# A change to a kernel

A Trainium2 kernel in raw Bass. Each change is traced through the code before it is run; then its result is given, and at the end why.

## The inputs

From the reference program:

~~~python
D_MODEL = 1024
BATCH = 1
SEQ = 128
DEPTH = 4
DEC_BATCH = 1
DEC_SEQ = 128
PAST_LEN = 128
GRID_W = 64
N_MIXERS = 3
N_POOL_LAYERS = (DEPTH + 2) // 3
N_ATTN_LAYERS = (DEPTH + 1) // 3
N_FOURIER_LAYERS = DEPTH // 3
POOL_WINDOWS = (2, 4, 8, 16)
POOL_GROUPS = 4
POOL_CH = D_MODEL // POOL_GROUPS
HEAD_DIM = 64
N_HEADS = D_MODEL // HEAD_DIM
WIN_ROWS = 8
WIN_COLS = 16
FOURIER_GROUPS = 4
N_EXPERTS = 16
N_EXPERT_GROUPS = 4
EXPERTS_PER_GROUP = N_EXPERTS // N_EXPERT_GROUPS
TOP_K = 2
D_EXPERT = 512
EPS = 1e-6
ATTN_SCALE = HEAD_DIM ** -0.5
kernel_name = 'hybrid_pool_natten_fourier_moe_dit_step'
_drawn_inputs = setup_inputs
def setup_inputs(seed: int = 0) -> dict:
    key = jax.random.key(seed)
    kk = jax.random.split(key, 24)
    D = D_MODEL
    def nrm(k, shape, s):
        return jax.random.normal(k, shape, jnp.float32) * s
    return {
        'x_prompt': nrm(kk[0], (BATCH, SEQ, D), 1.0),
        'x_sample': nrm(kk[1], (DEC_BATCH, DEC_SEQ, D), 1.0),
        'cache_k': nrm(kk[2], (DEC_BATCH, N_ATTN_LAYERS, PAST_LEN, N_HEADS, HEAD_DIM), 1.0),
        'cache_v': nrm(kk[3], (DEC_BATCH, N_ATTN_LAYERS, PAST_LEN, N_HEADS, HEAD_DIM), 1.0),
        'c': nrm(kk[4], (DEC_BATCH, D), 1.0),
        'c_ctx': nrm(kk[5], (D,), 1.0),
        'ada_w': nrm(kk[6], (DEPTH, D, 6 * D), 0.5 * D ** -0.5),
        'ada_b': nrm(kk[7], (DEPTH, 6 * D), 0.01),
        'norm1_g': 1.0 + nrm(kk[8], (DEPTH, D), 0.1),
        'norm2_g': 1.0 + nrm(kk[9], (DEPTH, D), 0.1),
        'pool_w': nrm(kk[10], (N_POOL_LAYERS, POOL_GROUPS, POOL_CH, POOL_CH), POOL_CH ** -0.5),
        'pool_scale': 1.0 + nrm(kk[11], (N_POOL_LAYERS, D), 0.1),
        'attn_wqkv': nrm(kk[12], (N_ATTN_LAYERS, D, 3 * D), D ** -0.5),
        'attn_wo': nrm(kk[13], (N_ATTN_LAYERS, D, D), D ** -0.5),
        'attn_rpb': nrm(kk[14], (N_ATTN_LAYERS, N_HEADS, 2 * WIN_ROWS - 1, 2 * WIN_COLS - 1), 0.1),
        'fourier_w': nrm(kk[15], (N_FOURIER_LAYERS, D, D), D ** -0.5),
        'router_w': nrm(kk[16], (D, N_EXPERTS), D ** -0.5),
        'router_b': nrm(kk[17], (N_EXPERTS,), 0.01),
        'moe_w_gate': nrm(kk[18], (DEPTH, N_EXPERTS, D, D_EXPERT), D ** -0.5),
        'moe_w_up': nrm(kk[19], (DEPTH, N_EXPERTS, D, D_EXPERT), D ** -0.5),
        'moe_w_down': nrm(kk[20], (DEPTH, N_EXPERTS, D_EXPERT, D), D_EXPERT ** -0.5),
        'final_norm_g': 1.0 + nrm(kk[21], (D,), 0.1),
    }
def setup_inputs(seed=0):
    import zlib
    import numpy as np
    out = dict(_drawn_inputs(seed))
    spreads = {}
    factors = {}
    for name, (base, spread) in spreads.items():
        noise = np.random.default_rng([zlib.crc32(name.encode()), seed]).standard_normal(out[name].shape)
        drawn = base * np.exp(spread * noise) if base else spread * noise
        out[name] = __import__('jax').numpy.asarray(drawn.astype(out[name].dtype))
    for name, factor in factors.items():
        out[name] = (out[name] * factor).astype(out[name].dtype)
    return out
~~~

## The kernel

This version passes the check below. Parts that the changes do not touch are left out, as marked.

~~~python
from contextlib import ExitStack
import numpy as np
import concourse.bass as bass
from concourse import mybir
F32 = mybir.dt.float32
F32R = mybir.dt.float32r
I32 = mybir.dt.int32
ALU = mybir.AluOpType
ACT = mybir.ActivationFunctionType
AX_X = mybir.AxisListType.X
P = 128
D = 1024
DB = D // P
SEQ = 128
NSEQ = 2
T = NSEQ * SEQ
DEPTH = 4
# ... lines 18 to 20 left out
E = 16
GROUP = 4
NG = E // GROUP
# ... lines 24 to 32 left out
KINDS = [l % 3 for l in range(DEPTH)]
HALF = D // 2
RING = 12
UNIT = 2048
THIRDS = 3
# ... lines 38 to 50 left out
FILLS = {1: (3, [4, 5, 8, 8]), 2: (9, [0, 1, 5, 5]), 3: (11, [0, 1, 3, 4])}
GROUP_UNITS = [
    (kind, e, h)
    for block, e in (("gu", 0), ("gu", 1), ("dn", 0), ("gu", 2), ("gu", 3), ("dn", 1), ("dn", 2), ("dn", 3))
    for kind, h in ([("gate", 0), ("up", 0), ("gate", 1), ("up", 1)] if block == "gu" else [("dn", 0), ("dn", 1)])
]
# ... lines 57 to 66 stand in the diff
    return 16 * sum(1 for of in SIDES[:l + 1] if side in of.values())
UNIT_AT, EXPERTS_AT, FIRST_OF_LAYER = {}, [], []
_n = 0
for _l in range(DEPTH):
    FIRST_OF_LAYER.append(_n)
    for _u in BEFORE_EXPERTS[_l]:
        UNIT_AT[_u] = _n
        _n += 1
    EXPERTS_AT.append(_n)
    _n += LAYER_UNITS
# ... lines 77 to 91 stand in the diff
DOWN_BANKS = [B_G, B_Y]
ACTS = 3
GATES_W = 2 * GROUP
TURNED_W = SEQ + GATES_W
HT_BANKS = [[0, 1, 2, B_ACC + 2], [B_ACC, B_ACC + 1, B_ACC + 2, B_ACC + 3]]
POOL_BANKS = [B_ACC + 3, B_ACC + 2, B_ACC, B_ACC + 1]
B_PART, B_LOG, TOKEN_BANKS = 0, B_Y, [B_ACC, B_ACC + 1, B_ACC + 2, B_T]
GATE_BANKS = [[(0, 1, 2, 2), (0, 1, 1, 1)], [(0, 1, 6, 7), (0, 1, 2, 7)], [(0, 1, 2, 3), (0, 1, 2, 7)], [(0, 1, 2, 2), (0, 1, 1, 1)]]
SQUARES = [2, 8, 3, 4, 3, 4, 3, 8, 3]
SQUARES_BY = [sum(SQUARES[:n + 1]) for n in range(2 * DEPTH + 1)]
PIECES = [1, 4, 2, 2, 2, 2, 2, 4, 2]
TURNED_BEFORE = [n - (n > 4) for n in range(2 * DEPTH)]
GROWN_BY = {3 * l + c: 2 * l + c for l in range(DEPTH) for c in (1, 2)}
C_IDENT, C_TRI, C_ONES, C_IOTA, C_SEL = 0, 128, 256, 384, 512
C_LIMITS, C_BEFORE, C_THRESH, C_PARTS, C_END = 1024, 1027, 1043, 1083, 1099
VALS = NSEQ * NG + NSEQ
def host_constants():
    i = np.arange(P)
    base = np.zeros((P, C_END), np.float32)
# ... lines 111 to 121 left out
    j = np.arange(GROUP)
    base[:, C_BEFORE:C_BEFORE + 16] = (j[None, :] < j[:, None]).reshape(1, 16)
    base[:, C_THRESH:C_THRESH + 4 * VALS] = np.concatenate([np.tile(j - 1, NSEQ * NG), np.tile(j - 2, NSEQ)])[None, :]
    base[:, C_PARTS:C_PARTS + E] = i[:, None] % 32 == np.arange(E)[None, :]
    pool = np.zeros((P, 4, P), np.float32)
    for g, win in enumerate((2, 4, 8, 16)):
# ... lines 128 to 138 left out
    half = SEQ // 2
    wn = 2 * np.pi * np.outer(i, i) / SEQ
    four[:, 0:half + 1] = np.cos(wn[:, 0:half + 1]) / np.sqrt(SEQ)
    four[:, half + 1:SEQ] = -np.sin(wn[:, 1:half]) / np.sqrt(SEQ)
# ... lines 143 to 147 left out
def landed(at, l, base):
    return base * 32 + (16 * (at // RING + 1) - 128 * l)
def used(u, l, base):
    return base * NU + (u + 1 - LAYER_UNITS * l)
def build(nc, x_prompt, x_sample, cache_k, cache_v, c, c_ctx, ada_w, ada_b, norm1_g, norm2_g, pool_w,
# ... lines 153 to 156 left out
    with ctx:
        def sb(name, shape, dt=F32, stack=ctx):
            return stack.enter_context(nc.sbuf_tensor(name, shape, dt))
        def sem(name):
            return ctx.enter_context(nc.semaphore(name))
        x = sb("x", [P, NSEQ, D])
        ring = sb("ring", [P, RING, UNIT])
        const = sb("const", [P, C_END])
        mods = sb("mods", [P, DEPTH, 6 * DB, NSEQ])
        amul = sb("amul", [P, DEPTH, 2, DB, NSEQ])
# ... lines 167 to 174 left out
        g2x = sb("g2x", [P, NSEQ, HALF])
        grow = sb("grow", [P, 2, 512])
        rows = sb("rows", [P, 512])
# ... lines 178 to 184 left out
        posx = sb("posx", [P, MAX_ROUNDS * NG + 1, NSEQ, GROUP])
        gx = sb("gx", [P, NG, NSEQ, GROUP])
        rounds = sb("rounds", [P, DEPTH], I32)
        r_sc = sb("r_sc", [P, NSEQ, E])
        r_val = sb("r_val", [P, VALS, GROUP])
        r_ge = sb("r_ge", [P, VALS, 16])
        r_by = sb("r_by", [P, 2, VALS, GROUP])
        r_pair = r_by[:, :, :, :].rearrange("p i n e -> p (i n e)")[:, 0:NSEQ * NG * 6].rearrange("p (n i) -> p n i", i=6)
        mstat = r_ge[:, 0:2, 0:12].rearrange("p a (i n) -> p a i n", i=3)
        r_top = sb("r_top", [P, VALS, GROUP])
# ... lines 195 to 197 left out
        r_pm = sb("r_pm", [P, NSEQ, NG, GROUP])
        r_cnt = sb("r_cnt", [P, 8])
        gslot = sb("gslot", [P, GROUP])
        spare = sb("spare", [P, UNIT])
        gpair = sb("gpair", [P, GROUP, 2])
        idg = sb("idg", [P, NSEQ, TURNED_W], F32R)
        ident = const[:, C_IDENT:C_IDENT + P]
# ... lines 205 to 208 left out
        before = const[:, C_BEFORE:C_BEFORE + 16]
        thresh = const[:, C_THRESH:C_THRESH + 4 * VALS].rearrange("p (n e) -> p n e", e=GROUP)
        parts = const[:, C_PARTS:C_PARTS + E]
        cond = vecs[:, 0:16]
        with ExitStack() as moe:
            hT = sb("hT", [P, DB, T], F32, moe)
            xh = sb("xh", [P, NSEQ, D], F32, moe)
            h_hi = sb("h_hi", [P, NSEQ, D], F32R, moe)
            h_lo = sb("h_lo", [P, NSEQ, D], F32R, moe)
            xg = sb("xg", [P, DB, GROUP, SLOTS], F32, moe)
            onehot = sb("onehot", [P, NSEQ, GROUP, P], F32R, moe)
            onehotT = sb("onehotT", [P, GROUP * NSEQ, TURNED_W], F32R, moe)
# ... lines 221 to 223 left out
        with ExitStack() as moe2:
            sb("moe2_hT", [P, DB, T], F32, moe2)
            y_hi = sb("y_hi", [P, NSEQ, HALF], F32R, moe2)
            y_lo = sb("y_lo", [P, NSEQ, HALF], F32R, moe2)
# ... lines 228 to 257 left out
        with ExitStack() as sd:
            sb("sd_before", [P, 11 * D], F32, sd)
            turned_side = sb("turned_side", [P, UNIT], F32, sd)
        with ExitStack() as bh:
            sb("bh_experts", [P, 13 * D + 64], F32, bh)
# ... lines 263 to 269 stand in the diff
            fsum = sb("fsum", [P, DB, T], F32, fr)
            fsine = sb("fsine", [P, 4, 2 * NSEQ, SEQ // 2], F32, fr)
            sb("fr_more", [P, D], F32, fr)
            fT = sb("fT", [P, DB, T], F32, fr)
            sb("fr_experts", [P, 3 * D + 64], F32, fr)
            kfour = sb("kfour", [P, P + 1024], F32, fr)
        psr = {0: psr_first, DEPTH - 1: grow[:, (DEPTH - 1) % 2, :]}
        part_sums = xh[:, 0, 0:T]
        oT = [o_first[:, b, :] if b < 4 else hT[:, b, :] for b in range(DB)]
        knew = ck
        ps = ctx.enter_context(nc.psum_tensor("ps", [P, 8, 512], F32))
        bias_dram = nc.dram_tensor("bias_rows", [3, P, HEADS], F32, kind="Internal").ap()
# ... lines 282 to 285 left out
        s_vt = sem("s_vt")
        s_vecs = sem("s_vecs")
        s_cact = sem("s_cact")
        s_slot = [sem(f"s_slot{k}") for k in range(RING)]
        s_side = {side: sem(f"s_side_{side}") for side in sides}
# ... lines 291 to 296 stand in the diff
        s_begun = sem("s_begun")
        s_adat = sem("s_adat")
        s_mod = sem("s_mod")
        s_grow = sem("s_grow")
        s_bc1 = sem("s_bc1")
# ... lines 302 to 350 left out
        s_lg = sem("s_lg")
        s_sig = sem("s_sig")
        s_tok = sem("s_tok")
# ... lines 354 to 363 left out
        s_yf = sem("s_yf")
        s_yh = sem("s_yh")
# ... lines 366 to 386 left out
        SUM_BANKS = [0, 1, 2, B_ACC + 2]
        SPECTRUM_BANKS = [4, 5, 7, 6]
        COS, SIN = SEQ // 2 + 1, SEQ // 2 - 1
        SINES_AT = 2 * NSEQ * COS
# ... lines 391 to 394 left out
        def _(sp):
            def load(at, src):
                sp.dma_start(ring[:, at % RING, :], src).then_inc(s_slot[at % RING], 16)
            def load_wide(at, src):
                sp.dma_start(ring[:, at % RING, :].rearrange("p (b n) -> p b n", n=512), src).then_inc(s_slot[at % RING], 16)
            def room(at, l, base):
                if at >= RING:
                    sp.wait_ge(s_used, used(USE_OF[at - RING], l, base))
            def before_experts(l, base):
                for n, (kind, a, b) in enumerate(BEFORE_EXPERTS[l]):
                    at = place(FIRST_OF_LAYER[l] + n, l)
                    room(at, l, base)
                    if kind == "ada":
                        t = a % THIRDS
                        load(at, ada_w[a // THIRDS, b * P:(b + 1) * P, t * UNIT:(t + 1) * UNIT])
                    elif kind == "pool":
                        sp.dma_start(ring[:, at % RING, :].rearrange("p (g b d) -> p g b d", g=4, b=2),
                                     pool_w[a].rearrange("g (b p) d -> p g b d", p=P)).then_inc(s_slot[at % RING], 16)
                    else:
                        w = {"qkv": attn_wqkv, "wo": attn_wo, "four": fourier_w}[kind][0]
                        load_wide(at, w.rearrange("(b p) n -> p b n", p=P)[:, 4 * b:4 * b + 4, a * 512:(a + 1) * 512])
# ... lines 416 to 443 stand in the diff
                for v, (kind, e, h) in enumerate(GROUP_UNITS):
# ... lines 445 to 457 stand in the diff
                    with sp.Fori(NG, n * NG) as k:
                        group(l, base, k)
                base = sp.snap(base + n * NG)
            for s in range(NSEQ):
                for r in range(2):
                    sp.wait_ge(s_yo, 2 * s + r + 1)
                    cols = slice(r * HALF, (r + 1) * HALF)
                    sp.dma_start((y_prompt, y_sample)[s][0][:, cols], x[:, s, cols]).then_inc(s_out, 16)
            sp.wait_ge(s_out, 64)
        @block.gpsimd
        def _(pool):
# ... lines 469 to 521 left out
            pool.wait_ge(s_behind, DEPTH - 1)
            pool.dma_start(gain[:, :], final_norm_g.partition_broadcast(P)).then_inc(s_kc, 16)
        @block.scalar
        def _(ac):
# ... lines 526 to 539 left out
            def normed_rows(n, src):
                ac.wait_ge(s_ms, n + 1)
                nc.scalar.activation(rt[:, :], ms[:, :], ACT.Sqrt).then_inc(s_rt, 1)
                if n == 2 * DEPTH:
                    return
                ac.wait_ge(s_rs, n + 1)
                for r in range(2):
                    nc.scalar.activation(xh[:, 0, r * HALF:(r + 1) * HALF], src[r], ACT.Copy, scale=rs[:, 0:1]).then_inc(s_xha, 1)
            X_ROWS = [x[:, 0, r * HALF:(r + 1) * HALF] for r in range(2)]
            SUMS = [ps[:, B_ACC + r, :] for r in range(2)]
            def squares_of_sums(l, base):
                ac.wait_ge(s_cmb, base * 4)
                for r in range(2):
                    square(SUMS[r], 0, r, r * HALF, HALF)
                ac.wait_ge(s_xd, 2 * l - 1)
                square(x[:, 1, 0:HALF], 1, 0, 0, HALF)
# ... lines 556 to 558 left out
            def modulated(l, which, n):
                ac.wait_ge(s_mod, 3 * l + (1 if which == 0 else 3))
                for j in (0, 2):
                    ac.wait_ge(s_hp, 4 * TURNED_BEFORE[n] + j + 1)
                    for b in (2 * j, 2 * j + 1):
                        for s in range(NSEQ):
                            at = (b % 2) * T + s * SEQ
                            ins = nc.scalar.activation(hT[:, b, s * SEQ:(s + 1) * SEQ], ps[:, HT_BANKS[n % 2][j], at:at + SEQ],
# ... lines 567 to 569 left out
            def first_gate_rows(l, s):
                for j in range(2):
                    ac.wait_ge(s_bc1, 4 * l + 2 * s + j + 1)
                    nc.scalar.activation(gb[:, s, j * HALF:(j + 1) * HALF], ps[:, GATE_BANKS[l][s][j], :],
# ... lines 574 to 596 left out
            def projected(l):
                for i in range(4):
                    ac.wait_ge(s_xr, XR_BEFORE[l] + i + 1)
                    cc, s = i // 2, i % 2
                    square(x[:, s, cc * HALF:(cc + 1) * HALF], s, cc, cc * HALF, HALF)
            def attention(l, base):
                def empty(i, dst):
                    if i in CLOSES:
                        ac.wait_ge(s_used, used(UNIT_AT[("qkv", CLOSES[i], 1)], l, base))
# ... lines 606 to 608 left out
                def blocks(of, b, n):
                    return of[:, b:b + n, :].rearrange("p d t -> p (d t)")
                def exps(hp):
# ... lines 612 to 614 left out
                    for e in range(2):
                        for half, (a, b) in enumerate(((0, P), (P, 3 * P))):
                            nc.scalar.activation(soft[:, hp % 2, e, a:b], ps[:, 6 + e, a:b], ACT.Exp, scale=SCALE,
                                                 bias=mstat[:, hp % 2, 1, 2 * e + half:2 * e + half + 1],
                                                 accum_out=mstat[:, hp % 2, 2, 2 * e + half:2 * e + half + 1]
# ... lines 620 to 664 left out
            def fourier(l):
                for i in range(4):
# ... lines 667 to 670 left out
                    first = bank[:, 0:SINES_AT].rearrange("p (c n) -> p c n", n=COS)
                    for c in range(2 * NSEQ):
                        g, s = 2 * (i // 2) + c // NSEQ, c % NSEQ
                        ends = fT[:, 2 * g + i % 2, s * SEQ:(s + 1) * SEQ].rearrange("p (e n) -> p e n", e=2)[:, :, 0]
                        ins = nc.scalar.activation(ends, first[:, c, 0:COS:COS - 1], ACT.Copy)
# ... lines 676 to 678 left out
            def router(l):
# ... lines 680 to 682 left out
                def high(i):
                    ac.wait_ge(s_tok, 4 * l + i + 1)
# ... lines 685 to 688 left out
                ac.wait_ge(s_lg, l + 1)
# ... lines 690 to 694 left out
            def group(l, it, first):
                it4 = ac.snap(it * 4)
                it8 = ac.snap(it * 8)
                it3 = ac.snap(it * 3)
                for j in range(4):
                    ac.wait_ge(s_ga, it4 + (j + 1))
                    nc.scalar.activation(xg[:, 2 * j:2 * j + 2, :, :].rearrange("p b e s -> p (b e s)"),
                                         ps[:, (B_G, B_T)[j % 2], :], ACT.Copy).then_inc(s_xg, 1)
                def copy_gate_up(e):
                    ac.wait_ge(s_used, used(EXPERTS_AT[l] + AT_IN_GROUP[("up", e, 1)], l, it))
                    nc.scalar.activation(gu[:, :, :], ps[:, B_GU, :].rearrange("p (m j) -> p j m", j=FB),
                                         ACT.Copy).then_inc(s_guc, 1)
                def silu(e):
                    ac.wait_ge(s_turn, it4 + (e + 1))
                    nc.scalar.activation(sg[:, :, :], ps[:, B_T, :].rearrange("p (j c) -> p j c", c=P)[:, :, 0:SLOTS],
                                         ACT.Silu).then_inc(s_silu, 1)
                def high_y(e):
                    if e > 0 or not first:
                        ac.wait_ge(s_cmb, it4 + e)
                    for s in range(NSEQ):
                        ac.wait_ge(s_yf, it8 + (2 * e + s + 1))
                        nc.scalar.activation(y_hi[:, s, :], y[:, s, :], ACT.Copy).then_inc(s_yh, 1)
                copy_gate_up(0)
                for i in range(3):
                    n = min(3, GROUP * NSEQ - 3 * i)
                    ac.wait_ge(s_oht, it3 + (i + 1))
                    nc.scalar.activation(onehotT[:, 3 * i:3 * i + n, :].rearrange("p e t -> p (e t)"),
                                         ps[:, TURNED_BANKS[i], 0:n * TURNED_W], ACT.Copy).then_inc(s_ohs, 1)
                silu(0)
                copy_gate_up(1)
                high_y(0)
                silu(1)
                copy_gate_up(2)
                silu(2)
                copy_gate_up(3)
                silu(3)
                for e in range(1, GROUP):
                    high_y(e)
            base = 0
            for l in range(DEPTH):
# ... lines 735 to 760 left out
                group(l, ac.snap(base + 0), True)
                ac.wait_ge(s_rounds, l + 1)
                n = ac.value_load(rounds[0:1, l:l + 1], min_val=1, max_val=MAX_ROUNDS)
                with ac.Fori(1, n * NG) as k:
                    group(l, ac.snap(base + k), False)
                base = ac.snap(base + n * NG)
                nc.scalar.preload_act_table(ACT.Sqrt)
            squares_of_sums(DEPTH, base)
            normed_rows(2 * DEPTH, None)
        @block.vector
        def _(v):
# ... lines 772 to 778 left out
            v.memset(posx[:, MAX_ROUNDS * NG, :, :], -1.0).then_inc(s_posx, 1)
            for s in range(NSEQ):
                v.tensor_copy(idg[:, s, 0:SEQ], ident).then_inc(s_idg, 1)
            v.memset(grow[:, :, :], 0.0).then_inc(s_y, 2 * GROUP)
# ... lines 783 to 796 left out
            X_ROWS = [x[:, 1, r * HALF:(r + 1) * HALF] for r in range(2)]
            SUMS = [ps[:, B_ACC + 2 + r, :] for r in range(2)]
            def normed_rows():
                for r in range(2):
                    v.tensor_scalar(xh[:, 1, r * HALF:(r + 1) * HALF], X_ROWS[r], rs[:, 1:2], None, ALU.mult).then_inc(s_xhd, 1)
            def new_rows(l, base):
# ... lines 803 to 806 left out
                link(v.scalar_tensor_tensor(xh[:, 1, HALF:D], X_ROWS[1], 1.0, X_ROWS[1], ALU.mult, ALU.mult,
                                            accum_out=ssq[:, 1, 1:2]))
            def modulated(l, which, n):
                v.wait_ge(s_mod, 3 * l + (1 if which == 0 else 3))
                for j in (1, 3):
                    v.wait_ge(s_hp, 4 * TURNED_BEFORE[n] + j + 1)
                    for b in (2 * j, 2 * j + 1):
                        for s in range(NSEQ):
                            at = (b % 2) * T + s * SEQ
                            ins = v.tensor_scalar(hT[:, b, s * SEQ:(s + 1) * SEQ], ps[:, HT_BANKS[n % 2][j], at:at + SEQ],
# ... lines 817 to 819 left out
            def ada_rows(t, l, base):
                v.wait_ge(s_used, used(UNIT_AT[("ada", t, ADA_UNITS - 1)], l, base))
                v.wait_ge(s_adab[t % 2], 64 * (t // 2 + 1))
                v.tensor_tensor(rows[:, :], ps[:, B_ADA, :], adabr[:, t % 2, :], ALU.add).then_inc(s_rows, 1)
                of, cc = t // THIRDS, t % THIRDS
                if cc > 0:
                    v.wait_ge(s_rows, t + 1)
                half = slice(0, 64) if cc == 1 else slice(64, 128)
                if cc == 1 and KINDS[of] == 0:
                    v.wait_ge(s_psr, 32 * (of // 3 + 1))
                    v.tensor_tensor(grow[half, of % 2, :], rows[half, :], psr[of][half, :], ALU.mult).then_inc(s_grow, 1)
                elif cc > 0:
                    v.tensor_copy(grow[half, of % 2, :], rows[half, :]).then_inc(s_grow, 1)
            def ada_begun(t, l, base):
                v.wait_ge(s_used, used(UNIT_AT[("ada", t, 3)], l, base))
# ... lines 835 to 837 left out
            def ada_mods(t):
                of, cc = t // THIRDS, t % THIRDS
                v.wait_ge(s_adat, t + 1)
                ins = v.tensor_copy(mods[:, of, cc * 16:(cc + 1) * 16, :].rearrange("p (j m) s -> p j m s", j=4),
# ... lines 842 to 844 left out
                else:
                    link(ins)
                    which = cc // 2
                    gain = vecs[:, 16 + which * 32 + of * DB:16 + which * 32 + (of + 1) * DB]
                    v.scalar_tensor_tensor(amul[:, of, which, :, :], mods[:, of, (1 + 3 * which) * DB:(2 + 3 * which) * DB, :], 1.0,
# ... lines 850 to 853 left out
            def mixer_pool(l):
# ... lines 855 to 857 left out
                v.wait_ge(s_used, used(UNIT_AT[("pool", j, 0)], l, bases[l]))
# ... lines 859 to 867 left out
            def projected(l, name, done_before, banks):
                for cc in range(2):
                    cols = slice(cc * HALF, (cc + 1) * HALF)
# ... lines 871 to 874 left out
                    v.wait_ge(s_used, used(UNIT_AT[(name, cc, 1)], l, bases[l]))
                    add_piece(ps[:, banks[2 * cc + 1], :], gb[:, 1, cols], x[:, 1, cols])
            def attention(l):
                base = bases[l]
                def empty(i, dst):
                    if i in CLOSES:
                        v.wait_ge(s_used, used(UNIT_AT[("qkv", CLOSES[i], 1)], l, base))
# ... lines 882 to 884 left out
                def blocks(of, b, n):
                    return of[:, b:b + n, :].rearrange("p d t -> p (d t)")
# ... lines 887 to 894 left out
                def normalise(hp):
# ... lines 896 to 898 left out
                    for half, (a, b) in enumerate(((0, P), (P, 3 * P))):
                        r = mstat[:, par, 0, half:4:2].unsqueeze(2).to_broadcast([P, 2, b - a])
# ... lines 901 to 953 left out
            def token_sums(l):
                v.wait_ge(s_mod, 3 * l + 1)
                for j in range(1, 4, 2):
# ... lines 957 to 965 left out
                    first = fsum[:, 2 * j - 2:2 * j + 2, :].rearrange("p b (s n) -> p b s n", s=NSEQ)[:, :, :, 0]
                    v.scalar_tensor_tensor(first, mods[:, l, 2 * j - 2:2 * j + 2, :], SEQ ** 0.5, first, ALU.mult, ALU.add).then_inc(s_f1s, 1)
            def fourier(l):
                def spectrum(i):
                    v.wait_ge(s_f2a, 2 * i + 2)
                    blocks = fT[:, 4 * (i // 2) + i % 2:4 * (i // 2) + i % 2 + 3, :]
                    of = ps[:, SPECTRUM_BANKS[i], 0:SINES_AT].rearrange("p (c n) -> p c n", n=COS)
# ... lines 973 to 993 left out
            def router(l):
# ... lines 995 to 1020 left out
                best = r_top[:, NSEQ * NG:VALS, :].rearrange("p s g -> p (s g)")
                v.tensor_tensor(mask.rearrange("p s (g e) -> p (s g) e", e=GROUP), r_top[:, 0:NSEQ * NG, :],
                                best.unsqueeze(2).to_broadcast([P, NSEQ * NG, GROUP]), ALU.mult).then_inc(s_mask, 1)
# ... lines 1024 to 1031 left out
                def places(r):
                    return v.tensor_scalar(posx[:, r * NG:(r + 1) * NG, :, :], pm.rearrange("p s g e -> p g s e"),
                                           -1.0 - SLOTS * r, None, ALU.add)
                link(places(0))
            def after_first_places(l):
# ... lines 1037 to 1040 left out
                for s in range(NSEQ):
                    ins = v.tensor_scalar(gx[:, :, s, :], r_w[:, s, :].rearrange("p (g e) -> p g e", g=NG),
                                          r_den[:, s:s + 1], None, ALU.mult)
                link(ins)
            def rounds_of(l):
                pm = r_pm[:, :, :, :]
                for r in range(1, MAX_ROUNDS):
                    v.tensor_scalar(posx[:, r * NG:(r + 1) * NG, :, :], pm.rearrange("p s g e -> p g s e"),
# ... lines 1049 to 1055 left out
            for l in range(DEPTH):
# ... lines 1057 to 1107 left out
                def onehots(group, count):
                    pos = posx[:, :, :, :].rearrange("p k s e -> p (k s e)")[:, bass.ds(group * 8, 8)]
# ... lines 1110 to 1113 left out
                def onehots_again(group):
                    pos = posx[:, :, :, :].rearrange("p k s e -> p (k s e)")[:, bass.ds(group * 8, 8)]
# ... lines 1116 to 1118 left out
                def gate_columns(group, count):
                    gate = gx[:, :, :, :].rearrange("p g s e -> p (g s e)")[:, bass.ds(group * 8, 8)].rearrange("p (s e) -> p s e", s=NSEQ)
# ... lines 1121 to 1124 left out
                def group(it, k_next, first):
                    it4 = v.snap(it * 4)
                    it8 = v.snap(it * 8)
                    it3 = v.snap(it * 3)
                    def product(e):
                        v.wait_ge(s_silu, it4 + (e + 1))
                        v.tensor_tensor(acts[:, e % ACTS, :, :], sg[:, :, :],
                                        ps[:, B_T, :].rearrange("p (j c) -> p j c", c=P)[:, :, SLOTS:2 * SLOTS],
                                        ALU.mult).then_inc(s_prod, 1)
                    def output(e):
                        v.wait_ge(s_used, used(EXPERTS_AT[l] + AT_IN_GROUP[("dn", e, 1)], l, it))
                        v.wait_ge(s_y, it8 + (2 * GROUP + 2 * e))
                        for s in range(NSEQ):
                            v.scalar_tensor_tensor(y[:, s, :], ps[:, DOWN_BANKS[e % 2], :], gslot[:, e:e + 1], g2x[:, s, :],
                                                   ALU.mult, ALU.mult).then_inc(s_yf, 1)
                    def low_y(e):
                        if e > 0 or not first:
                            v.wait_ge(s_cmb, it4 + e)
                        for s in range(NSEQ):
                            v.wait_ge(s_yh, it8 + (2 * e + s + 1))
                            v.tensor_tensor(y_lo[:, s, :], y[:, s, :], y_hi[:, s, :].bitcast(F32), ALU.subtract).then_inc(s_y, 1)
                    v.wait_ge(s_ohs, it3 + 3)
                    flat = onehotT[:, :, :].rearrange("p e t -> p (e t)").bitcast(F32)
                    per = NSEQ * TURNED_W + 2
                    of = [bass.AP(tensor=flat.tensor, offset=flat.offset + s * TURNED_W + SEQ, ap=[flat.ap[0], [per, GROUP], [1, 2]])
                          for s in range(NSEQ)]
                    v.tensor_tensor(gpair[:, :, :], of[0], of[1], ALU.add).then_inc(s_gslot, 1)
                    v.wait_ge(s_gslot, it * 2 + 1)
                    v.tensor_tensor(gslot[:, :], gpair[:, :, 0], gpair[:, :, 1], ALU.add).then_inc(s_gslot, 1)
                    onehots(k_next, it + (l + 2))
                    onehots_again(k_next)
                    gate_columns(v.snap(k_next & (NG - 1)), it + (l + 2))
                    v.wait_ge(s_gslot, it * 2 + 2)
                    product(0)
                    output(0)
                    low_y(0)
                    product(1)
                    product(2)
                    output(1)
                    product(3)
                    low_y(1)
                    for e in (2, 3):
                        output(e)
                        low_y(e)
# ... lines 1169 to 1177 left out
                group(v.snap(base + 0), 1, True)
                n = v.value_load(rounds[0:1, l:l + 1], min_val=1, max_val=MAX_ROUNDS)
                with v.Fori(1, n * NG) as k:
                    group(v.snap(base + k), v.snap(k + 1), False)
                bases.append(v.snap(base + n * NG))
            new_rows(DEPTH, bases[DEPTH])
            norm_chain(2 * DEPTH)
            v.wait_ge(s_kc, 64)
            for s in range(NSEQ):
                for r in range(2):
                    cols = slice(r * HALF, (r + 1) * HALF)
                    src = ps[:, B_ACC + r, :] if s == 0 else x[:, s, cols]
# ... lines 1190 to 1192 left out
        def _(pe):
            def unit(u, l, base):
                return passed(place(u, l), l, base)
            def passed(at, l, base):
                pe.wait_ge(s_slot[at % RING], landed(at, l, base))
                return ring[:, at % RING, :]
            def ada(t, a, b, l, base):
                if a == 0 and t > 0:
                    pe.wait_ge(s_mod, t)
                for i in range(a, b):
                    w = unit(UNIT_AT[("ada", t, i)], l, base)
# ... lines 1204 to 1206 left out
                    mm.then_inc(s_used, 1)
# ... lines 1208 to 1210 left out
            def keep_busy(n):
                for i in range(n):
                    pe.transpose(ps[:, 2, (i % 4) * P:(i % 4 + 1) * P], ident, ident)
            def ada_turn(t):
                pe.wait_ge(s_rows, t + 1)
                for m in range(4):
                    mm = pe.transpose(ps[:, B_ADA, m * P:(m + 1) * P], rows[:, m * P:(m + 1) * P], ident)
                mm.then_inc(s_adat, 1)
            def normed(n, between=None):
                for j in range(4):
# ... lines 1221 to 1223 left out
                    if j == 2 and between is not None:
# ... lines 1225 to 1228 left out
                    for b in (2 * j, 2 * j + 1):
                        for s in range(NSEQ):
                            at = (b % 2) * T + s * SEQ
                            mm = pe.transpose(ps[:, HT_BANKS[n % 2][j], at:at + SEQ], xh[:, s, b * P:(b + 1) * P], ident)
# ... lines 1233 to 1261 left out
            def gates(l, s):
# ... lines 1263 to 1269 left out
            def mixer_pool(l, base):
                j = l // 3
                w = unit(UNIT_AT[("pool", j, 0)], l, base).rearrange("p (g b d) -> p g b d", g=4, b=2)
                for g in range(4):
# ... lines 1274 to 1280 left out
                    for s in range(NSEQ):
                        for b in range(2):
                            mm = pe.matmul(ps[:, POOL_BANKS[g], s * 256:(s + 1) * 256], hT[:, 2 * g + b, s * SEQ:(s + 1) * SEQ],
                                           w[:, g, b, :], start=(b == 0), stop=(b == 1))
                    mm.then_inc(s_used if g == 3 else s_z, 1)
# ... lines 1286 to 1295 left out
            def project(l, base, name, src, banks, between=None):
                for cc in range(2):
                    if cc == 1 and between is not None:
                        between()
                    for s in range(NSEQ):
                        if (cc, s) == (0, 1):
                            gates(l, 1)
                        if cc == 1:
                            pe.wait_ge(s_g2x, 2 * l + 2)
                        for h in range(2):
                            w = unit(UNIT_AT[(name, cc, h)], l, base)
# ... lines 1307 to 1311 left out
                        else:
                            mm.then_inc(s_used, 2)
            def attention(l, base):
                def room(i):
# ... lines 1316 to 1318 left out
                    if k is not None:
# ... lines 1320 to 1325 left out
                def done(i, mm):
                    if i in CLOSES:
                        mm.then_inc(s_used, 2)
                    else:
                        mm.then_inc(s_job, 1)
                def weights(cc):
                    return [unit(UNIT_AT[("qkv", cc, h)], l, base) for h in range(2)]
                def by_channel(i, w, n):
                    room(i)
                    for d in range(2):
                        for b in range(DB):
# ... lines 1337 to 1339 left out
                            mm = pe.matmul(ps[:, JOB_BANK[i], d * T:(d + 1) * T], w[b // 4][:, at:at + P], hT[:, b, :],
                                           start=(b == 0), stop=(b == DB - 1))
                    done(i, mm)
                def by_token(i, w, s):
                    room(i)
                    for b in range(DB):
                        at = (b % 4) * 512
                        mm = pe.matmul(ps[:, JOB_BANK[i], :], hT[:, b, s * SEQ:(s + 1) * SEQ], w[b // 4][:, at:at + 512],
                                       start=(b == 0), stop=(b == DB - 1))
                    done(i, mm)
                def turned(i, src):
                    room(i)
                    for n in range(4):
                        mm = pe.transpose(ps[:, JOB_BANK[i], n * P:(n + 1) * P], src[n], ident)
                    done(i, mm)
                def scores(hp):
                    if hp >= 1:
                        pe.wait_ge(s_exp, 4 * hp)
                    for i, (q, keys) in enumerate(((qT[:, hp, 0:SEQ], kT[:, hp, 0:SEQ]), (qT[:, hp, SEQ:T], kT[:, hp, SEQ:T]),
# ... lines 1359 to 1363 left out
                def turn(hp):
# ... lines 1365 to 1367 left out
                    for e in range(2):
                        for i in range(3):
                            mm = pe.transpose(ps[:, e, i * P:(i + 1) * P], soft[:, hp % 2, e, i * P:(i + 1) * P], ident)
                    mm.then_inc(s_pt2, 1)
                def attend(hp):
# ... lines 1373 to 1375 left out
                    for i, (at, values) in enumerate(((0, vtok[:, 0, :]), (SEQ, vtok[:, 1, :]), (SEQ, cv[:, :]))):
# ... lines 1377 to 1388 left out
                for n in range(2):
                    turned(CK_TURNS + n, [ck[:, (4 * n + i) * P:(4 * n + i + 1) * P] for i in range(4)])
                emptied(K0)
                emptied(K0 + 1)
                turned(K_TURN0, [kT[:, i, 0:SEQ] for i in range(4)])
# ... lines 1394 to 1436 left out
                turned(K_TURN1, [kT[:, 4 + i, 0:SEQ] for i in range(4)])
# ... lines 1438 to 1450 left out
                gates(l, 0)
# ... lines 1452 to 1455 left out
            def fourier(l, base):
# ... lines 1457 to 1473 left out
                for i in range(4):
                    pair, d = i // 2, i % 2
                    pe.wait_ge(s_f1s, pair + 1)
                    for part, (at, n, to) in enumerate(((0, COS, 0), (COS, SIN, SINES_AT))):
# ... lines 1478 to 1484 left out
                gates(l, 0)
# ... lines 1486 to 1488 left out
            def router(l, base):
                if l == 0:
                    pe.wait_ge(s_rw_in, 32)
                for b in range(DB):
                    if b % 2 == 0:
                        part_of_h(2 * l + 1, b // 2)
                    mm = pe.matmul(ps[32 * (b % 4):32 * (b % 4 + 1), B_PART, 0:T], rw[:, b, :], hT[:, b, :],
                                   start=(b < 4), stop=(b >= 4))
                mm.then_inc(s_part, 1)
                def by_token(i):
                    s, half = i // 2, i % 2
                    for n in range(4):
                        mm = pe.transpose(ps[:, TOKEN_BANKS[i], n * P:(n + 1) * P], hT[:, 4 * half + n, s * SEQ:(s + 1) * SEQ], ident)
                    mm.then_inc(s_tok, 1)
                by_token(0)
                by_token(1)
                pe.wait_ge(s_g2x, 2 * l + 2)
                pe.wait_ge(s_sums, l + 1)
                for s in range(NSEQ):
                    mm = pe.matmul(ps[:, B_LOG, s * E:(s + 1) * E], part_sums[:, s * SEQ:(s + 1) * SEQ], parts, start=True, stop=True)
                mm.then_inc(s_lg, 1)
# ... lines 1510 to 1516 stand in the diff
                begin(0)
                if l == 0:
                    ada(3, 0, 4, l, base)
                pe.wait_ge(s_mask, l + 1)
                pe.matmul(ps[:, B_LOG, 2 * E:3 * E], tri, r_mask[:, 0, :], start=True, stop=True)
                pe.matmul(ps[:, B_LOG, 3 * E:4 * E], ones, r_mask[:, 0, :], start=True, stop=False)
                pe.matmul(ps[:, B_LOG, 3 * E:4 * E], tri, r_mask[:, 1, :], start=False, stop=True)
                pe.matmul(ps[:, B_LOG, 4 * E:5 * E], ones, r_mask[:, 0, :], start=True, stop=False)
# ... lines 1525 to 1531 stand in the diff
            pe.wait_ge(s_vec_in, 16 * N_VECTOR_LOADS)
            pe.transpose(ps[:, 0, 0:80], vrow[0:80, :], ident[0:80, 0:80]).then_inc(s_vt, 1)
            pe.wait_ge(s_cact, 1)
            def backwards():
                pe.wait_ge(s_kattn, 16)
                pe.wait_ge(s_bias, 16)
                for d in range(3):
                    mm = pe.matmul(ps[:, 7, d * HEADS:(d + 1) * HEADS], rheads[:, d, :], ident[0:32, 0:HEADS], start=True, stop=True)
# ... lines 1540 to 1544 left out
            for l in range(DEPTH):
# ... lines 1546 to 1580 left out
                elif KINDS[l] == 1:
                    attention(l, base)
                    normed(2 * l + 1)
                    ada_turn(8)
                else:
                    fourier(l, base)
# ... lines 1587 to 1606 stand in the diff
                        for d in range(2):
                            b = 2 * j + d
                            n2 = 0
                            for h in (h_hi, h_lo):
                                for s in range(NSEQ):
# ... lines 1612 to 1615 left out
                    def gate_up(e, h):
                        if e > 0 and h == 0:
                            pe.wait_ge(s_guc, it4 + e)
                        wg, wu = half("gate", e, h), half("up", e, h)
# ... lines 1620 to 1627 left out
                        mg.then_inc(s_used, 1)
                        mu.then_inc(s_used, 1)
                    def turn_onehots():
                        pe.wait_ge(s_oh2, oh)
                        pe.wait_ge(s_xg, it4 + 4)
                        pe.wait_ge(s_idg, oh * 2 + NSEQ)
                        if first:
                            pe.wait_ge(s_rounds, l + 1)
                        for i in range(GROUP * NSEQ):
                            e, s = i // NSEQ, i % NSEQ
# ... lines 1638 to 1644 stand in the diff
                    def turn(e):
                        pe.wait_ge(s_guc, it4 + (e + 1))
                        if e == 0:
                            pe.wait_ge(s_ohs, it3 + 1)
                        else:
                            pe.wait_ge(s_prod, it4 + e)
                        for j in range(FB):
                            mm = pe.transpose(ps[:, B_T, j * P:(j + 1) * P], gu[:, j, :], ident)
                        mm.then_inc(s_turn, 1)
                    def down(e):
# ... lines 1655 to 1661 left out
                        for h in range(2):
                            w = half("dn", e, h)
                            for i in range(2):
                                j = 2 * h + i
                                for r in range(2):
                                    mm = pe.matmul(ps[r * SLOTS:(r + 1) * SLOTS, DOWN_BANKS[e % 2], :], acts[:, e % ACTS, j, :],
                                                   w[:, i * D + r * HALF:i * D + (r + 1) * HALF],
                                                   start=(j == 0), stop=(j == FB - 1))
                            mm.then_inc(s_used, 1)
                    def combine(e, it8, ago=0):
                        for s in range(NSEQ):
                            pe.wait_ge(s_y, it8 + (2 * GROUP * (1 - ago) + 2 * e + s + 1))
                            for of in (y_hi, y_lo):
                                for r in range(2):
                                    part = slice(r * SLOTS, (r + 1) * SLOTS)
                                    mm = pe.matmul(ps[:, B_ACC + 2 * s + r, :], onehotT[part, NSEQ * e + s, 0:SEQ],
                                                   of[part, s, :], start=False, stop=False, skip_group_check=True)
# ... lines 1679 to 1682 left out
                    if not first:
                        combine(GROUP - 1, it8, 1)
# ... lines 1685 to 1696 left out
                    combine(0, it8)
                    gate_up(3, 0)
                    turn(2)
                    gate_up(3, 1)
                    down(1)
                    turn(3)
                    down(2)
                    combine(1, it8)
# ... lines 1705 to 1715 stand in the diff
                combine(GROUP - 1, pe.snap(base * 8), 1)
                if l + 1 < DEPTH:
                    fill(l + 1, 1, base)
                    if l == 2:
                        keep_busy(14)
# ... lines 1721 to 1725 left out
def kernel(**inputs):
# ... lines 1727 to 1734 left out
    for name, a in given.items():
        arrays[f"in_{name}_dram"] = a
        args.append(nc.dram_tensor(f"in_{name}_dram", a.shape, _mybir.dt.from_np(a.dtype), kind="ExternalInput").ap())
    for i, (shape, dtype) in enumerate(_OUTS):
        dt = _mybir.dt.from_np(_np.dtype(dtype))
        args.append(nc.dram_tensor(f"out_{i}_dram", shape, dt, kind="ExternalOutput").ap())
# ... lines 1741 to 1743 left out
~~~

## The check

Each version is built for the chip and then run in the instruction-level simulator with its race detector on. The run must end, and the outputs must be finite and agree with the reference within bounds. A version can fail by a data race, a semaphore race, a deadlock, NaN or inf, wrong values, a read of memory that it has not written, or a refusal by the build. The simulator fills memory that was never written with NaN and refuses most reads of bytes that still belong to an earlier tile.

## Change 1, to the kernel above

~~~diff
--- before.py
+++ after.py
@@ -57,10 +57,11 @@
 NU = len(GROUP_UNITS)
 AT_IN_GROUP = {u: i for i, u in enumerate(GROUP_UNITS)}
 LAYER_UNITS = NG * NU
-SIDES = [{0: "spare", 7: "rows", 9: "channels"}] + [
-    {0: "spare", 1: "gates", 2: "turned", 3: "behind", 7: "rows", 9: "channels"}] * (DEPTH - 1)
-SIDE_UNITS = [{GROUP_UNITS[i]: side for i, side in of.items()} for of in SIDES]
-RING_UNITS = [[i for i in range(NU) if i not in of] for of in SIDES]
+PEELED = 3
+EARLY = [{}] + [{1: "gates", 2: "turned"}] * (DEPTH - 1)
+LATE = [{42: "spare", 50: "rows", 58: "channels", 66: "x"}] + [
+    {32: "behind", 42: "spare", 50: "rows", 58: "channels", 66: "x"}] * (DEPTH - 1)
+SIDES = [{**EARLY[l], **LATE[l]} for l in range(DEPTH)]
 SIDES_BEFORE = [sum(len(of) for of in SIDES[:l]) for l in range(DEPTH + 1)]
 AHEAD_OF_SIDES = 8
 def side_landed(side, l):
@@ -77,15 +78,11 @@
 def place(u, l):
     v = u - EXPERTS_AT[l]
     return u - SIDES_BEFORE[l] - sum(1 for i in SIDES[l] if i < v)
-def place_later(u, l):
-    return u - SIDES_BEFORE[l + 1]
 USE_OF = {}
 for _l in range(DEPTH):
-    for _u in range(FIRST_OF_LAYER[_l], EXPERTS_AT[_l] + NU):
+    for _u in range(FIRST_OF_LAYER[_l], EXPERTS_AT[_l] + LAYER_UNITS):
         if _u - EXPERTS_AT[_l] not in SIDES[_l]:
             USE_OF[place(_u, _l)] = _u
-    for _u in range(EXPERTS_AT[_l] + NU, EXPERTS_AT[_l] + LAYER_UNITS):
-        USE_OF[place_later(_u, _l)] = _u
 B_GU, B_T, B_Y, B_G, B_ACC = 0, 1, 2, 3, 4
 B_ADA = B_G
 TURNED_BANKS = [B_T, B_Y, B_G]
@@ -263,7 +260,7 @@
             behind = sb("behind", [P, UNIT], F32, bh)
         sides = {"gates": gb[:, :, :].rearrange("p s d -> p (s d)"), "turned": turned_side[:, :], "behind": behind[:, :],
                  "spare": spare[:, :], "rows": xh[:, :, :].rearrange("p s d -> p (s d)"),
-                 "channels": hT[:, :, :].rearrange("p b t -> p (b t)")}
+                 "channels": hT[:, :, :].rearrange("p b t -> p (b t)"), "x": x[:, :, :].rearrange("p s d -> p (s d)")}
         with ExitStack() as fr:
             sb("fr_hT", [P, DB, T], F32, fr)
             sb("fr_xh", [P, NSEQ, D], F32, fr)
@@ -291,6 +288,7 @@
         s_used = sem("s_used")
         s_behind = sem("s_behind")
         s_issue = sem("s_issue")
+        s_x_held = sem("s_x_held")
         s_adab = [sem(f"s_adab{k}") for k in range(2)]
         s_psr = sem("s_psr")
         s_rows = sem("s_rows")
@@ -416,28 +414,41 @@
             def half(kind, l, e, h):
                 w = {"gate": moe_w_gate, "up": moe_w_up, "dn": moe_w_down}[kind]
                 return w[l, e, :, :].rearrange("(p b) n -> p (b n)", p=P)[:, h * UNIT:(h + 1) * UNIT]
-            def load_side(i, l):
-                kind, e, h = GROUP_UNITS[i]
-                side = SIDES[l][i]
-                sp.dma_start(sides[side], half(kind, l, e, h)).then_inc(s_side[side], 16)
-            def first_group(l, base):
-                load_side(0, l)
-                for n, i in enumerate(RING_UNITS[l]):
+            def load_side(v, l, base):
+                kind, e, h = GROUP_UNITS[v % NU]
+                side = SIDES[l][v]
+                for v2, before in SIDES[l - 1].items() if l > 0 else ():
+                    if before == side:
+                        sp.wait_ge(s_used, used(EXPERTS_AT[l - 1] + v2, l, base))
+                sp.dma_start(sides[side], half(kind, l, v // NU * GROUP + e, h)).then_inc(s_side[side], 16)
+            def load_late(l, base):
+                at = {side: v for v, side in LATE[l].items()}
+                if l > 0:
+                    load_side(at["behind"], l, base)
+                load_side(at["spare"], l, base)
+                sp.wait_ge(s_lg, l + 1)
+                load_side(at["rows"], l, base)
+                sp.wait_ge(s_tok, 4 * (l + 1))
+                load_side(at["channels"], l, base)
+                sp.wait_ge(s_x_held, l + 1)
+                load_side(at["x"], l, base)
+            def first_round(l, base):
+                n = 0
+                for v in range(LAYER_UNITS):
+                    if v in SIDES[l]:
+                        continue
                     if n == AHEAD_OF_SIDES and l > 0:
                         sp.wait_ge(s_xr, 4 * (l + 1))
                         sp.wait_ge(s_kv, 32)
-                        load_side(1, l)
-                        load_side(2, l)
-                        load_side(3, l)
+                        for v2 in EARLY[l]:
+                            load_side(v2, l, base)
                     if n == RING:
-                        sp.wait_ge(s_lg, l + 1)
-                        load_side(7, l)
-                        sp.wait_ge(s_tok, 4 * (l + 1))
-                        load_side(9, l)
-                    kind, e, h = GROUP_UNITS[i]
-                    at = place(EXPERTS_AT[l] + i, l)
+                        load_late(l, base)
+                    kind, e, h = GROUP_UNITS[v % NU]
+                    at = place(EXPERTS_AT[l] + v, l)
                     room(at, l, base)
-                    load(at, half(kind, l, e, h))
+                    load(at, half(kind, l, v // NU * GROUP + e, h))
+                    n += 1
             def group(l, base, k):
                 it = sp.snap(base + k)
                 e0 = sp.snap((k & (NG - 1)) * GROUP)
@@ -445,13 +456,11 @@
                     u = EXPERTS_AT[l] + v
                     sp.wait_ge(s_used, used(u - RING, l, it))
                     sp.sem_inc(s_issue, 1)
-                    load(place_later(u, l), half(kind, l, e0 + e, h))
+                    load(place(u + PEELED * NU, l), half(kind, l, e0 + e, h))
             base = 0
             for l in range(DEPTH):
                 before_experts(l, base)
-                first_group(l, base)
-                with sp.Fori(1, NG) as k:
-                    group(l, base, k)
+                first_round(l, base)
                 sp.wait_ge(s_rounds, l + 1)
                 n = sp.value_load(rounds[0:1, l:l + 1], min_val=1, max_val=MAX_ROUNDS)
                 with sp.If(n > 1):
@@ -1510,7 +1519,7 @@
                 by_token(2)
                 by_token(3)
                 def begin(i):
-                    pe.matmul(ps[:, B_ACC + i, :], ident, x[:, i // 2, (i % 2) * HALF:(i % 2 + 1) * HALF],
+                    return pe.matmul(ps[:, B_ACC + i, :], ident, x[:, i // 2, (i % 2) * HALF:(i % 2 + 1) * HALF],
                               start=True, stop=False, skip_group_check=True)
                 begin(3)
                 pe.wait_ge(s_tlo, 4 * l + 1)
@@ -1525,7 +1534,7 @@
                 pe.matmul(ps[:, B_LOG, 4 * E:5 * E], ones, r_mask[:, 1, :], start=False, stop=True).then_inc(s_pos, 1)
                 pe.wait_ge(s_tlo, 4 * l + 3)
                 begin(1)
-                begin(2)
+                begin(2).then_inc(s_x_held, 1)
                 if l == 0:
                     pe.wait_ge(s_begun, 1)
                 pe.wait_ge(s_tlo, 4 * l + 4)
@@ -1587,20 +1596,22 @@
                     normed(2 * l + 1)
                     ada_turn(10)
                 router(l, base)
-                def group(it, g, first):
+                def group(it, k):
+                    first = k == 0
                     it4 = pe.snap(it * 4)
                     it8 = pe.snap(it * 8)
                     it3 = pe.snap(it * 3)
                     oh = pe.snap(it + (l + 1))
                     def half(kind, e, h):
-                        u = EXPERTS_AT[l] + AT_IN_GROUP[(kind, e, h)]
-                        if not first:
-                            return passed(place_later(u, l), l, it)
-                        if (kind, e, h) in SIDE_UNITS[l]:
-                            side = SIDE_UNITS[l][(kind, e, h)]
+                        v = (PEELED if k is None else k) * NU + AT_IN_GROUP[(kind, e, h)]
+                        u = EXPERTS_AT[l] + v
+                        if k is None:
+                            return passed(place(u, l), l, it - PEELED)
+                        if v in SIDES[l]:
+                            side = SIDES[l][v]
                             pe.wait_ge(s_side[side], side_landed(side, l))
                             return sides[side]
-                        return unit(u, l, it)
+                        return unit(u, l, base)
                     def gather(j):
                         if j >= 2:
                             pe.wait_ge(s_xg, it4 + (j - 1))
@@ -1638,7 +1649,7 @@
                             at2 = (i % 3) * TURNED_W
                             mm = pe.matmul(ps[:, TURNED_BANKS[i // 3], at2:at2 + TURNED_W], onehot[:, s, e, :], idg[:, s, :],
                                            start=True, stop=True)
-                            if i == 0 and first and l > 0:
+                            if i == 0 and k == 2 and l > 0:
                                 mm.then_inc(s_behind, 1)
                             if i % 3 == 2 or i == GROUP * NSEQ - 1:
                                 mm.then_inc(s_oht, 1)
@@ -1705,11 +1716,13 @@
                     down(3)
                     combine(2, it8)
                     return combine
-                combine = group(pe.snap(base + 0), 0, True)
+                combine = group(pe.snap(base + 0), 0)
+                for k in range(1, PEELED):
+                    combine = group(pe.snap(base + k), k)
                 pe.wait_ge(s_rounds, l + 1)
                 n = pe.value_load(rounds[0:1, l:l + 1], min_val=1, max_val=MAX_ROUNDS)
-                with pe.Fori(1, n * NG) as k:
-                    combine = group(pe.snap(base + k), pe.snap(k & (NG - 1)), False)
+                with pe.Fori(PEELED, n * NG) as k:
+                    combine = group(pe.snap(base + k), None)
                 base = pe.snap(base + n * NG)
                 if l + 1 < DEPTH:
                     fill(l + 1, 0, base)
~~~

### Trace

1. The hunks, in order.
   - SIDES hunk: PEELED = 3. Sides now sit at 1 and 2 (EARLY) and 32, 42, 50, 58, 66 (LATE), with a new side "x". SIDE_UNITS and RING_UNITS go.
   - place hunk: place_later goes, and USE_OF covers all LAYER_UNITS with the one place.
   - sides dictionary: "x" is the buffer x, viewed as [P, 2048].
   - Semaphore s_x_held is added.
   - SP: load_side, load_late and first_round replace first_group. The dynamic loop covers only k >= NG.
   - PE router: begin returns its matmul, and begin(2) increments s_x_held.
   - PE group: k is a Python number for groups 0, 1, 2 and None in the Fori. half is rewritten.
   - s_behind is now incremented at k == 2.
   - PE loop: three static groups, then Fori(3, n * NG).

2. Ring arithmetic. GROUP_UNITS has 4*4 + 4*2 = 24 units, so NU = 24 and LAYER_UNITS = 96. All sides lie below 72, so `place` for v >= 72 subtracts every side of the layer. Group 3 has v = 72..95, and PE calls passed(place(u), l, it - 3). With it = base + 3 that gives base, so landed is base*32 + 16*(at // 12 + 1) - 128*l, the same as a static load. For k = 4 it gains 32, which is two laps of 12 slots for 24 units. SP loads place(u + 72), which is the same slot. This agrees.

3. Does SP free a slot too early in the dynamic rounds? For k = 4, v = 0, it waits for used(u - 12, l, base + 4), which is unit 96 - 12 = 84 of the layer. Unit 84 is a ring unit 12 places back, because no side lies in 72..95. The wait covers the right reader. In the static part, room uses USE_OF[at - 12], now filled for all 96 units less the sides. Closed.

4. Does load_late hang SP? At l = 0, n reaches 12 at v = 14, since sides 1 and 2 are absent there and 0..11 fill twelve loads; EARLY[0] is empty, so in fact v = 12. At l > 0 it is v = 14. SP then waits for s_lg, s_tok and s_x_held. PE reaches begin(2) after ada(3, 0, 4) at l = 0; those units are numbered before the experts, because used counts in that order and SP loads before_experts first. No expert unit is needed before begin(2). No cycle shows.

5. The side "x". Its last PE readers are begin(3), begin(0), begin(1), begin(2). The Trainium skill's PSUM page says matmuls start and complete in program order, so s_x_held covers all four. Earlier readers of x feed the norm whose transposes PE has already waited for. squares_of_sums waits for `ac.wait_ge(s_cmb, base * 4)`, which comes after the last combine, and unit 66 is read in group 2. The lines that refill x are partly left out; those printed come after the combine. Nothing printed breaks this one.

6. The side "behind", v = 32, is group 1 unit 8, ("dn", 0, 0). s_behind now fires at the turn_onehots of group 2, later on the same in-order engine. At most one increment per layer with l > 0 gives DEPTH - 1 = 3, as the pool waits. Closed.

7. The side "rows" is xh, moved from v = 7 to v = 50. Does anything write those bytes before group 2? Layout, in units of D floats: moe holds hT at 0..2D (8*256 = 2048 floats) and xh at 2D..4D (2*1024). moe2 opens after moe is closed, reserves "moe2_hT" for 0..2D, then allocates y_hi [P, 2, 512], 1024 floats, at 2D..3D, and y_lo at 3D..4D. The other stacks fit the same base: h_hi, h_lo and xg take 2D each and onehot takes D, so onehotT starts at 11D, exactly where sd_before puts turned_side. So y_hi and y_lo together are the bytes of xh.

8. Old order at v = 7, ("up", 1, 1) of group 0. The first y_hi write is high_y(0), after s_yf, after `v.wait_ge(s_used, used(EXPERTS_AT[l] + AT_IN_GROUP[("dn", e, 1)], l, it))` with index 9. PE had by then waited for s_side of "rows" and read unit 7, so both the DMA and its reader preceded the y_hi write. That is what made the overlay legal.

9. New order, layer 0. SP issues the "rows" DMA after s_lg >= 1, during first_round. PE waits for s_side["rows"] only inside half at v = 50, which is 2*24 + 2, ("gate", 0, 1) of group 2. In group 0, ACT runs high_y(0): for `first` there is no s_cmb wait, only s_yf >= it8 + 1, and then `nc.scalar.activation(y_hi[:, s, :], y[:, s, :], ACT.Copy)`. s_yf rests on used up to unit 9, which comes from ring units alone. Could another wait on that path carry the landing of "rows"? The ring units 0 to 9 wait on s_slot for loads that SP issues before the "rows" DMA, which starts only at n == RING; the Trainium skill's DMA page says two DMAs through one engine are not ordered and gives the completion semaphore as the ordering. So no wait orders the DMA write of xh against the ACT write of y_hi, nor against the vector write of y_lo in low_y(0).

10. Consequence even when the DMA lands first: groups 0 and 1 write y_hi and y_lo eight times before unit 50, so PE at v = 50 would multiply by expert outputs instead of weights. At that point the values are wrong as well.

11. The other late sides. "channels" is hT at 0..2D, which moe2 reserves, and its load waits for s_tok 4*(l+1). "spare" is its own tensor. load_side also waits for the earlier layer's use. None of these collides in the printed lines.

12. Forecast. The unordered pair, DMA into xh and ACT into y_hi, is present in the first layer on every schedule and is met in group 0, before unit 50 consumes the clobbered weights. With the race detector on, the data race comes first.

Verdict before the run: it fails with a data race (chance of passing: 4 in 100).

### Result

The version failed with a data race.

~~~text
RaceCondition: Single-core race (core 0)
WRITE(y_hi) without proper synchronization with prior op WRITE(xh) that updates s_side_rows to 16, but this WRITE only waited on s_side_rows >= 0. The prior op is SDMA packets on HWDGE queue of SP (qSPDynamicHW) engines 0,1,2,3,4,5,6,7,8,9,10,11,12,13,14,15 (#42 on engine 0).
Prior Instruction I-124 :  SP DMACopy wait:S[s_lg]>=1 out=[dt.float32@xh_set:[[2048, 128], [1, 2048]]] in=[dt.float32@in_moe_w_gate_dram_set+4196352:[[4096, 128], [1, 2048]]] queue=qSPDynamicHW mode=Copy oob_is_err=True cce_op=AluOpType.bypass single_packet=False ant_dge_precooked=True  update:S[s_side_rows]+=16
Current Instruction I-2810 : ACT Activation wait:S[s_yf]>=1 out=[dt.float32r@y_hi_set:[[1024, 128], [1, 512]]] in=[dt.float32@gb_set:[[2048, 128], [1, 512]], 0, 1, 0] func=ActivationFunctionType.Copy  update:S[s_yh]++1
~~~

## Why change 1 failed

Another version passed the same check. Against the failing version (the hunks that bear on the fault; one other is left out):

~~~diff
--- before.py
+++ after.py
@@ -58,9 +58,9 @@
 AT_IN_GROUP = {u: i for i, u in enumerate(GROUP_UNITS)}
 LAYER_UNITS = NG * NU
 PEELED = 3
-EARLY = [{}] + [{1: "gates", 2: "turned"}] * (DEPTH - 1)
-LATE = [{42: "spare", 50: "rows", 58: "channels", 66: "x"}] + [
-    {32: "behind", 42: "spare", 50: "rows", 58: "channels", 66: "x"}] * (DEPTH - 1)
+EARLY = [{7: "rows"}] + [{1: "gates", 2: "turned", 7: "rows"}] * (DEPTH - 1)
+LATE = [{44: "spare", 54: "channels", 64: "x"}] + [
+    {34: "behind", 44: "spare", 54: "channels", 64: "x"}] * (DEPTH - 1)
 SIDES = [{**EARLY[l], **LATE[l]} for l in range(DEPTH)]
 SIDES_BEFORE = [sum(len(of) for of in SIDES[:l]) for l in range(DEPTH + 1)]
 AHEAD_OF_SIDES = 8
@@ -414,24 +414,21 @@
             def half(kind, l, e, h):
                 w = {"gate": moe_w_gate, "up": moe_w_up, "dn": moe_w_down}[kind]
                 return w[l, e, :, :].rearrange("(p b) n -> p (b n)", p=P)[:, h * UNIT:(h + 1) * UNIT]
-            def load_side(v, l, base):
+            def load_side(v, l):
                 kind, e, h = GROUP_UNITS[v % NU]
                 side = SIDES[l][v]
-                for v2, before in SIDES[l - 1].items() if l > 0 else ():
-                    if before == side:
-                        sp.wait_ge(s_used, used(EXPERTS_AT[l - 1] + v2, l, base))
                 sp.dma_start(sides[side], half(kind, l, v // NU * GROUP + e, h)).then_inc(s_side[side], 16)
-            def load_late(l, base):
+            def load_late(l):
                 at = {side: v for v, side in LATE[l].items()}
                 if l > 0:
-                    load_side(at["behind"], l, base)
-                load_side(at["spare"], l, base)
+                    load_side(at["behind"], l)
+                load_side(at["spare"], l)
                 sp.wait_ge(s_lg, l + 1)
-                load_side(at["rows"], l, base)
+                load_side(7, l)
                 sp.wait_ge(s_tok, 4 * (l + 1))
-                load_side(at["channels"], l, base)
+                load_side(at["channels"], l)
                 sp.wait_ge(s_x_held, l + 1)
-                load_side(at["x"], l, base)
+                load_side(at["x"], l)
             def first_round(l, base):
                 n = 0
                 for v in range(LAYER_UNITS):
@@ -440,10 +437,10 @@
                     if n == AHEAD_OF_SIDES and l > 0:
                         sp.wait_ge(s_xr, 4 * (l + 1))
                         sp.wait_ge(s_kv, 32)
-                        for v2 in EARLY[l]:
-                            load_side(v2, l, base)
+                        load_side(1, l)
+                        load_side(2, l)
                     if n == RING:
-                        load_late(l, base)
+                        load_late(l)
                     kind, e, h = GROUP_UNITS[v % NU]
                     at = place(EXPERTS_AT[l] + v, l)
                     room(at, l, base)
~~~

The stacked allocations put `y_hi` on bytes of `xh`: in `moe`, `hT` takes 0..2D and `xh` 2D..4D; in `moe2`, `moe2_hT` reserves 0..2D, then `y_hi` takes 2D..3D and `y_lo` 3D..4D.

The change puts "rows" (`xh`) at unit 50, ("gate", 0, 1) of group 2. The message's source offset confirms it: expert 8 × 524288 + 2048 = 4196352. I-124 starts after `s_lg` >= 1, but `s_side_rows` is awaited only when PE reaches unit 50. In group 0, ACT's `high_y(0)` (I-2810) waits for `s_yf` >= 1, which rests on units 0 to 9; in layer 0 all of these are ring units. So nothing orders the DMA before the write, and the message shows `s_side_rows >= 0`.

In the original kernel "rows" was unit 7. PE awaited and read it before unit 9, and `output(0)` waits for unit 9 before `s_yf` rises.

The repair restores `7: "rows"`, issues `load_side(7, l)` after `s_lg`, and loads just units 1 and 2 in the early spot. The bytes stay shared, but PE again awaits and reads "rows" before the first `y_hi` write. The rule comes from the message and the code's waits; the DMA page says the completion semaphore is the ordering.

A chip would be harmed (not run): group outputs overwrite the weights before unit 50 reads them, or a late DMA overwrites `y_hi`.

The trace in hindsight. The forecast was right. Steps 7 to 9 decided it: the shared bytes, the old protection through units 7 and 9, and the missing wait in group 0; the message names that pair. Step 4 first says "At l = 0, n reaches 12 at v = 14"; with `EARLY[0]` empty it is v = 12, as the same step then corrects. Step 10's "eight times before unit 50" rests on left-out lines: `combine(2, it8)` of group 1 proves seven pairs, while the place of the last `combine` against `gate_up(0, 1)` in group 2 is not printed. The wrong values of step 10 are gone in the passing version, where unit 7 is read first. Step 5 partly rests on left-out writers of `x`; the pass of the repaired version, which keeps that side, raises no objection in the simulator.

To carry over. When a prefetch into a buffer that shares bytes with another tensor is moved to a later consumer, list every write to the overlaid tensor between the load and the new read, and check that each waits for the consumer's read, and through it for that load's semaphore.
